# A change to a kernel

A Trainium2 kernel in raw Bass. Each change is traced through the code before it is run; then its result is given, and at the end why.

## The inputs

From the reference program:

~~~python
D_MODEL = 1024
BATCH = 1
SEQ = 512
DEPTH = 2
DIFF_HEADS = 4
DIFF_QK_DIM = 32
DIFF_V_DIM = 64
MLA_HEADS = 6
MLA_Q_RANK = 256
MLA_KV_RANK = 128
MLA_NOPE_DIM = 64
MLA_ROPE_DIM = 32
MLA_V_DIM = 64
DIL_HEADS = 6
DIL_HEAD_DIM = 64
DIL_PAIRS = ((128, 1), (512, 4), (2048, 16))
BAND_BLOCK = 64
Q_BLOCK = 128
ROPE_THETA = 10000.0
A_QK_WIDTH = DIFF_HEADS * 2 * DIFF_QK_DIM
A_WIDTH = DIFF_HEADS * DIFF_V_DIM
B_WIDTH = MLA_HEADS * MLA_V_DIM
C_WIDTH = DIL_HEADS * DIL_HEAD_DIM
MIX_WIDTH = A_WIDTH + B_WIDTH + C_WIDTH
IN_WIDTH = 2 * A_QK_WIDTH + A_WIDTH + MLA_Q_RANK + MLA_KV_RANK + MLA_ROPE_DIM + 3 * C_WIDTH
PEER_HEADS = 8
PEER_N_KEYS = 128
PEER_N_EXPERTS = PEER_N_KEYS * PEER_N_KEYS
PEER_QUERY_DIM = 256
PEER_HALF_DIM = PEER_QUERY_DIM // 2
PEER_TOPK = 16
PEER_CHUNK = 128
DEEPNORM_ALPHA = (2 * DEPTH) ** 0.25
DEEPNORM_BETA = (8 * DEPTH) ** -0.25
LN_EPS = 1e-5
NEG_INF = -1e30
kernel_name = 'hybrid_diff_mla_dilated_peer_encoder'
def setup_inputs(seed: int = 0) -> dict:
    key = jax.random.key(seed)
    ks = jax.random.split(key, 17)
    def nrm(k, shape, scale):
        return jax.random.normal(k, shape, jnp.float32) * scale
    L = DEPTH
    return {
        'x': nrm(ks[0], (BATCH, SEQ, D_MODEL), 1.0),
        'w_in': nrm(ks[1], (L, D_MODEL, IN_WIDTH), D_MODEL ** -0.5),
        'diff_lambda': nrm(ks[2], (L, 4, DIFF_QK_DIM), 0.1),
        'diff_subln_g': 1.0 + nrm(ks[3], (L, DIFF_V_DIM), 0.02),
        'mla_q_norm_g': 1.0 + nrm(ks[4], (L, MLA_Q_RANK), 0.02),
        'mla_kv_norm_g': 1.0 + nrm(ks[5], (L, MLA_KV_RANK), 0.02),
        'mla_w_uq': nrm(ks[6], (L, MLA_Q_RANK, MLA_HEADS * (MLA_NOPE_DIM + MLA_ROPE_DIM)), MLA_Q_RANK ** -0.5),
        'mla_w_ukv': nrm(ks[7], (L, MLA_KV_RANK, MLA_HEADS * (MLA_NOPE_DIM + MLA_V_DIM)), MLA_KV_RANK ** -0.5),
        'w_o': nrm(ks[8], (L, MIX_WIDTH, D_MODEL), MIX_WIDTH ** -0.5 * DEEPNORM_BETA),
        'ln1_g': 1.0 + nrm(ks[9], (L, D_MODEL), 0.02),
        'ln1_b': nrm(ks[10], (L, D_MODEL), 0.02),
        'peer_w_q': nrm(ks[11], (L, D_MODEL, PEER_HEADS * PEER_QUERY_DIM), D_MODEL ** -0.5),
        'peer_sub_keys': nrm(ks[12], (L, PEER_HEADS, 2, PEER_N_KEYS, PEER_HALF_DIM), PEER_HALF_DIM ** -0.5),
        'peer_u': nrm(ks[13], (L, PEER_N_EXPERTS, D_MODEL), D_MODEL ** -0.5),
        'peer_v': nrm(ks[14], (L, PEER_N_EXPERTS, D_MODEL), DEEPNORM_BETA),
        'ln2_g': 1.0 + nrm(ks[15], (L, D_MODEL), 0.02),
        'ln2_b': nrm(ks[16], (L, D_MODEL), 0.02),
    }
def setup_inputs(seed=0):
    import zlib
    import numpy as np
    out = dict(_drawn_inputs(seed))
    spreads = {}
    factors = {'diff_subln_g': 2.941, 'mla_q_norm_g': 5.79, 'mla_kv_norm_g': 5.149}
    for name, (base, spread) in spreads.items():
        noise = np.random.default_rng([zlib.crc32(name.encode()), seed]).standard_normal(out[name].shape)
        drawn = base * np.exp(spread * noise) if base else spread * noise
        out[name] = __import__('jax').numpy.asarray(drawn.astype(out[name].dtype))
    for name, factor in factors.items():
        out[name] = (out[name] * factor).astype(out[name].dtype)
    return out
~~~

## The kernel

This version passes the check below. Parts that the changes do not touch are left out, as marked.

~~~python
import math
from contextlib import ExitStack
import numpy as np
import concourse.bass as bass
from concourse import mybir
F32 = mybir.dt.float32
F32R = mybir.dt.float32r
U32 = mybir.dt.uint32
BF16 = mybir.dt.bfloat16
ALU = mybir.AluOpType
ACT = mybir.ActivationFunctionType
AX_X = mybir.AxisListType.X
ds = bass.ds
P = 128
L = 2
T = 512
D = 1024
TB = T // P
DC = D // P
# ... lines 20 to 23 left out
A_W, C_W = AH * ADV, CH * CDK
# ... lines 25 to 28 left out
COL_C = COL_KR + BROPE
IN_W = COL_C + 3 * C_W
UQ_W = BH * (BNOPE + BROPE)
UKV_W = BH * (BNOPE + BV)
PH, NK, TOPK = 8, 128, 16
NEXP = NK * NK
ALPHA = (2 * L) ** 0.25
LN_EPS = 1e-5
IN_G, IN_N = 8, IN_W // 8
O_G, O_N = 4, D // 4
W_PER = IN_G + O_G
JA, JB, JC = 2 * AH, BH, CH
JOBS = JA + JB + JC
DK = BNOPE + BROPE
VD = 64
MAPS = JOBS * TB
QB = 2 * PH
# ... lines 46 to 60 stand in the diff
NEG = -3.0e38
MASK_W = T + 3 * P
class Steps:
    def __init__(self, eng, sem):
        self.eng, self.sem, self.base, self.n = eng, sem, 0, 0
    def at(self, base):
        self.base, self.n = base, 0
    def done(self, ins):
        ins.then_inc(self.sem, 1)
        self.n += 1
    def wait(self):
        self.eng.wait_ge(self.sem, self.base + self.n)
    def wait_apart(self, waited):
        self.wait()
        self.eng.sem_inc(waited, 1)
def build(nc, a, out):
    ctx = ExitStack()
    base = (nc.sbuf_base + 63) // 64 * 64
    limit = nc.sbuf_usable_end
    class Region:
        def __init__(self, start):
            self.start, self.end = start, start
        def tile(self, name, shape, dt):
            size = int(np.prod(shape[1:])) * (2 if dt == BF16 else 4)
            t = nc.alloc_sbuf_tensor_at(name, list(shape), dt, offset=self.end)
            self.end += (size + 63) // 64 * 64
            assert self.end <= limit, (name, self.end, limit)
            return t
    keep = Region(base)
    x_tok = keep.tile("x_tok", [P, TB, D], F32)
    t_hi = keep.tile("t_hi", [P, DC, T], F32R)
    t_lo = keep.tile("t_lo", [P, DC, T], F32R)
    ident = keep.tile("ident", [P, P], F32)
    iota = keep.tile("iota", [P, P], F32)
# ... lines 95 to 109 left out
    mean_var = keep.tile("mean_var", [P, TB, 2], F32)
    ln_dev = keep.tile("ln_dev", [P, TB], F32)
    ln_inv = keep.tile("ln_inv", [P, TB], F32)
# ... lines 113 to 118 stand in the diff
    ln_rows = nc.alloc_sbuf_tensor_at("ln_rows", [P, 2, D], F32, offset=att.end)
    ln_rows_at = att.end
# ... lines 121 to 154 left out
    o_q = kv_b[:].rearrange("p t d -> p (t d)")[:, 0:TB * A_W].rearrange("p (t h d) -> p t h d", t=TB, h=AH)
    pr = Region(keep.end)
# ... lines 157 to 163 stand in the diff
    scores = pr.tile("scores", [P, UNITS, 2, NK], F32)
    tk = Region(pr.end)
    opt16 = tk.tile("opt16", [P, 2, TOPK, TOPK], BF16)
    wk = tk.tile("wk", [P, 2, NK], F32)
    wk2 = tk.tile("wk2", [P, 2, NK], F32)
    v16 = tk.tile("v16", [P, 2, TOPK], F32)
    x16 = tk.tile("x16", [P, 2, TOPK], U32)
    x16f = tk.tile("x16f", [P, 2, TOPK], F32)
    cand = tk.tile("cand", [P, TOPK, TOPK], F32)
    cand2 = tk.tile("cand2", [P, TOPK * TOPK], F32)
    c16 = tk.tile("c16", [P, TOPK], F32)
    ci = tk.tile("ci", [P, TOPK], U32)
    cab = tk.tile("cab", [P, 2, TOPK], U32)
    cabf = tk.tile("cabf", [P, 2, TOPK], BF16)
    eq = tk.tile("eq", [P, 2, TOPK, TOPK], F32)
    c_all = tk.tile("c_all", [P, UNITS, TOPK], F32)
    i_all = tk.tile("i_all", [P, 2, UNITS * TOPK], F32)
# ... lines 181 to 204 stand in the diff
    consts_set = sem("consts_set")
    s_lay = sem("s_lay")
    s_keys, s_ln = sem("s_keys"), sem("s_ln")
    s_wraw = [sem(f"s_wraw{s}") for s in range(2)]
    s_straw = [sem(f"s_straw{s}") for s in range(2)]
    s_gh = [sem(f"s_gh{s}") for s in range(2)]
    s_hst = [sem(f"s_hst{s}") for s in range(2)]
    s_gst = [sem(f"s_gst{s}") for s in range(2)]
    s_out = sem("s_out")
    tr_ps, tr_hi, tr_lo = sem("tr_ps"), sem("tr_hi"), sem("tr_lo")
# ... lines 215 to 223 left out
    lam_s, lam_e = sem("lam_s"), sem("lam_e")
    ln_var, ln_sd, ln_scaled, ln_norm, ln_done, ln_tail = (sem(n) for n in (
        "ln_var", "ln_sd", "ln_scaled", "ln_norm", "ln_done", "ln_tail"))
    st_h, st_used = sem("st_h"), sem("st_used")
    st_l = [sem(f"st_l{s}") for s in range(2)]
    pq_ready, sc_ps, sc_ev = sem("pq_ready"), sem("sc_ps"), sem("sc_ev")
    warm_done, gelu_done = sem("warm_done"), sem("gelu_done")
# ... lines 231 to 237 stand in the diff
    dve_step, pool_step = sem("dve_step"), sem("pool_step")
    def parts_of(g):
# ... lines 240 to 242 left out
    def _(sp):
        for dst, src in ((x_tok[:], a["x"]), (ident[:], a["ident"]), (iota[:], a["iota"])):
# ... lines 245 to 250 stand in the diff
            for s in range(2):
                w_load(s, s, a["w_in"][l, s])
# ... lines 253 to 286 left out
            with sp.Fori(0, EB // 2 - 2) as i:
                for s in range(2):
                    gelu_store(i, s)
                    st_load(i + QB // 2 + 2, s, a["peer_u"][l, 2 * i + 4 + s])
            for s in range(2):
# ... lines 292 to 305 stand in the diff
                sp.sem_inc(waited, 1)
            with sp.Fori(1, EB // 2) as i:
# ... lines 308 to 310 left out
        sp.wait_ge(ln_done, LN_D * 2 * L + LN_D)
        sp.wait_ge(ln_tail, 2 * L + 1)
# ... lines 313 to 315 left out
    def _(pool):
        step = Steps(pool, pool_step)
# ... lines 318 to 322 left out
        per = n_a * JA + 4 + n_b * JB + 2 + n_c * JC + n_mix + 2
        with pool.Fori(0, L) as l:
# ... lines 325 to 434 left out
            def norm_tail(u):
                xs = x_tok[:, TB - 1]
# ... lines 437 to 441 left out
                nc.gpsimd.tensor_tensor(xs, xs, ln_rows[:, 1], ALU.add).then_inc(ln_tail, 1)
            norm_tail(0)
            def rest_block(m, s):
                pool.wait_ge(st_h, ST_PER * l + 2 * m + s + 1)
                nc.gpsimd.tensor_tensor(st_lo[:, s].rearrange("p c f -> p (c f)"), st_raw[:, s],
                                        st_hi[:, s].rearrange("p c f -> p (c f)").bitcast(F32),
# ... lines 448 to 461 stand in the diff
        act.sem_inc(q_ev, PRIME)
        act.sem_inc(pt_act, 1)
        act.sem_inc(s_exp, PRIME)
        act.sem_inc(pj_act, 2 * PRIME)
        act.sem_inc(gelu_done, PRIME)
        act.sem_inc(sc_ev, PRIME)
# ... lines 468 to 473 left out
        with act.Fori(0, L) as l:
# ... lines 475 to 553 left out
            def round_block(m, s):
                act.wait_ge(s_straw[s], (ST_PER // 2 * l + m + 1) * 16)
                act.wait_ge(st_used, ST_PER * l + 2 * m + s + 1)
                nc.scalar.copy(st_hi[:, s].rearrange("p c f -> p (c f)"), st_raw[:, s]).then_inc(st_h, 1)
            round_block(0, 0)
            def deviation(u):
# ... lines 560 to 562 left out
                nc.scalar.activation(x_tok[:, TB - 1], x_tok[:, TB - 1], ACT.Identity, bias=ln_shift[:, TB - 1:TB],
                                     scale=ln_inv[:, TB - 1:TB]).then_inc(ln_norm, 1)
            deviation(0)
            round_chunks(2)
            def keep_query(f, s):
                act.wait_ge(st_used, ST_PER * l + f + 1 + PRIME)
                nc.scalar.copy(pq[:, s], ps[:, s]).then_inc(pq_ready, 1)
            def keep_scores(f, s):
                act.wait_ge(sc_ps, QB * l + f + 1)
                dst = scores[:].rearrange("p (t h) k n -> p t (h k) n", t=TB)[:, :, ds(f, 1), :]
                nc.scalar.copy(dst, ps[:, 2 + s].rearrange("p (t o n) -> p t o n", t=TB, o=1)).then_inc(sc_ev, 1)
            def gelu(m, s):
# ... lines 575 to 581 stand in the diff
                round_block(i + 1, 0)
                keep_query(2 * i + 1, 1)
                keep_scores(2 * i, 0)
                keep_scores(2 * i + 1, 1)
            def load_table(n):
# ... lines 587 to 624 stand in the diff
                with act.Fori(0, BODIES) as q:
                    stage_body(2 * w2 + 1, 1, q, True)
                with act.Fori(0, BODIES) as q:
                    stage_body(2 * w2 + 2, 0, q, True)
# ... lines 629 to 635 stand in the diff
                act.wait_ge(wt_f, EB * l + b + 1 + PRIME)
                act.wait_ge(st_used, ST_PER * l + QB + EB + b + 1)
                nc.scalar.copy(wt_hi[:, s], w_f[:, s]).then_inc(wt_h, 1)
# ... lines 639 to 646 left out
    def _(dve):
        step = Steps(dve, dve_step)
        dve.sem_inc(pj_dve, 2 * PRIME)
        dve.sem_inc(k_ev, PRIME)
        dve.sem_inc(pt_dve, 1)
        dve.sem_inc(s_min, PRIME)
# ... lines 653 to 664 stand in the diff
                for c in range(DC):
                    dve.wait_ge(tr_hi, DC * (3 * l + u) + c + 1)
                    nc.vector.tensor_tensor(t_lo[:, c], ps[:, c], t_hi[:, c].bitcast(F32),
                                            ALU.subtract).then_inc(tr_lo, 1)
            def rest_block(n):
                dve.wait_ge(st_h, ST_PER * l + n + 1)
                nc.vector.tensor_tensor(st_lo[:, 0].rearrange("p c f -> p (c f)"), st_raw[:, 0],
                                        st_hi[:, 0].rearrange("p c f -> p (c f)").bitcast(F32),
                                        ALU.subtract).then_inc(st_l[0], 1)
# ... lines 674 to 808 left out
            def layer_norm(u, at, last):
# ... lines 810 to 821 left out
                for tb in range(LN_D):
                    xs = x_tok[:, tb]
# ... lines 824 to 826 left out
                for tb in range(LN_D):
                    xs = x_tok[:, tb]
                    nc.vector.scalar_tensor_tensor(out=xs, in0=xs, scalar=ln_inv[:, tb:tb + 1], in1=ln_rows[:, 1],
                                                   op0=ALU.mult, op1=ALU.add).then_inc(ln_done, 1)
                assert step.n == n_ln
            layer_norm(0, at, last)
# ... lines 833 to 841 stand in the diff
            dve.sem_inc(waited, 1)
            def top16(sets):
                for values, idx, spare, src in sets:
                    step.done(nc.vector.max(values[:, 0:8], src))
                step.wait_apart(waited)
                for values, idx, spare, src in sets:
                    step.done(nc.vector.max_index(idx[:, 0:8], values[:, 0:8], src))
                    step.done(nc.vector.match_replace(spare, values[:, 0:8], src, NEG))
                step.wait_apart(waited)
                for values, idx, spare, src in sets:
                    step.done(nc.vector.max(values[:, 8:16], spare))
# ... lines 853 to 873 stand in the diff
                step.done(nc.vector.tensor_copy(cabf[:].rearrange("p a b -> p (a b)"),
                                                cab[:].rearrange("p a b -> p (a b)")))
                step.wait()
                ab = "p a b c -> p (a b) c"
                step.done(nc.vector.tensor_tensor(
# ... lines 879 to 892 stand in the diff
            nc.vector.tensor_tensor(c_all[:], c_all[:], c_top[:].unsqueeze(2).to_broadcast([P, UNITS, TOPK]),
                                    ALU.subtract).then_inc(gate_sub, 1)
            dve.wait_ge(gate_exp, l + 1)
            step.done(nc.vector.tensor_reduce(z_all[:, 0], e_all[:], AX_X, ALU.add))
            step.wait()
            step.done(nc.vector.reciprocal(z_all[:, 1], z_all[:, 0]))
# ... lines 899 to 951 stand in the diff
                    for half in range(2):
                        last = row_stats(tb - 1, half)
            layer_norm(1, at, last)
    @block.tensor
    def _(pe):
        pe.sem_inc(pj_ps, PRIME * TB)
        pe.sem_inc(qk_tr, PRIME)
# ... lines 959 to 965 stand in the diff
            nc.tensor.matmul(dst, lhs[0], rhs[0], start=first, stop=False)
            nc.tensor.matmul(dst, lhs[0], rhs[1], start=False, stop=False)
            return nc.tensor.matmul(dst, lhs[1], rhs[0], start=False, stop=last)
        with pe.Fori(0, L) as l:
            def turn(src, norms=None):
                for tb in range(TB):
# ... lines 972 to 975 left out
                    for c in range(DC):
                        last = nc.tensor.transpose(ps[:, c, tb * P:(tb + 1) * P], src[:, tb, c * P:(c + 1) * P],
# ... lines 978 to 1108 left out
            for k in range(O_G):
                if k >= 2:
                    pe.wait_ge(pj_res, TB * (O_G * l + k - 1))
# ... lines 1112 to 1123 stand in the diff
                pe.wait_ge(pq_ready, QB * l + f + 1)
                pe.wait_ge(sc_ev, QB * l + f + 1)
                for tb in range(TB):
                    rows = slice(tb * P, (tb + 1) * P)
                    last = nc.tensor.matmul(ps[:, 2 + s, tb * NK:(tb + 1) * NK], pq[:, s, rows],
                                            keys[:, ds(f, 1)].rearrange("p o n -> p (o n)"), start=True, stop=True)
# ... lines 1130 to 1136 stand in the diff
            with pe.Fori(1, QB // 2) as i:
# ... lines 1138 to 1172 stand in the diff
                pe.wait_ge(st_l[s], ST_PER // 2 * l + (QB + EB) // 2 + i + 1 + 1)
# ... lines 1174 to 1187 stand in the diff
                for s in range(2):
                    gather(i, s)
# ... lines 1190 to 1192 left out
def rope_table(width):
    half = width // 2
# ... lines 1195 to 1204 left out
def kernel(**inputs):
# ... lines 1206 to 1214 left out
    arrays = {
        "x": x["x"].reshape(TB, P, D).transpose(1, 0, 2),
        "ident": np.eye(P, dtype=np.float32),
        "iota": np.tile(np.arange(P, dtype=np.float32), (P, 1)),
# ... lines 1219 to 1225 left out
        "ln1": np.stack([x["ln1_g"], x["ln1_b"]], 1), "ln2": np.stack([x["ln2_g"], x["ln2_b"]], 1),
        "peer_w_q": columns(x["peer_w_q"], QB),
# ... lines 1228 to 1233 stand in the diff
    aps = {k[3:]: nc.dram_tensor(k, v.shape, mybir.dt.from_np(v.dtype), kind="ExternalInput").ap()
           for k, v in arrays.items()}
# ... lines 1236 to 1239 left out
~~~

## The check

Each version is built for the chip and then run in the instruction-level simulator with its race detector on. The run must end, and the outputs must be finite and agree with the reference within bounds. A version can fail by a data race, a semaphore race, a deadlock, NaN or inf, wrong values, a read of memory that it has not written, or a refusal by the build. The simulator fills memory that was never written with NaN and refuses most reads of bytes that still belong to an earlier tile.

## Change 1, to the kernel above

~~~diff
--- before.py
+++ after.py
@@ -46,15 +46,26 @@
 EB = NEXP // P
 ST_PER = QB + 2 * EB
 UNITS = TB * PH
-WIN, WIN_T = 8, T // 8
+SLOTS = PH * TOPK
+DB = TB - 1
+TN = T - P
+URING, VRING = 8, 4
+SPARSE_U0 = PH
+SPARSE_UN = SLOTS // URING
+ZONE_R, ZONE_B0, ZONE_BN = 4, 16, 18
+WIN, WIN_T = 6, TN // 6
 GRP = 4
 RING = 4
-BODY_T = 16
+OH_T = 16
+OH_G = OH_T // GRP
+BODY_T = 32
 GROUPS = BODY_T // GRP
 BODIES = WIN_T // BODY_T
+STORES = 2 * BODIES
 WIN_D = WIN // 2 - 1
 T_D = 2 * WIN_D * WIN_T
-assert IN_G * IN_N == IN_W and 2 * UNITS + 2 * WIN * BODIES == EB
+PRE = EB // 2 - WIN * BODIES
+assert IN_G * IN_N == IN_W and SPARSE_U0 + SPARSE_UN <= UNITS and EB == SLOTS
 PRIME = 2
 LN_D = TB - 1
 BIG = 1.0e30
@@ -113,6 +124,7 @@
     ln_shift = keep.tile("ln_shift", [P, TB], F32)
     eps = keep.tile("eps", [P, 1], F32)
     warm = keep.tile("warm", [P, 1], F32)
+    e_base = keep.tile("e_base", [P, 1], F32)
     att = Region(keep.end)
     h = att.tile("h", [P, TB, IN_W], F32)
     w_raw = att.tile("w_raw", [P, 2, DC * IN_N], F32)
@@ -157,7 +169,7 @@
     st_raw = pr.tile("st_raw", [P, 2, DC * P], F32)
     st_hi = pr.tile("st_hi", [P, 2, DC, P], F32R)
     st_lo = pr.tile("st_lo", [P, 2, DC, P], F32R)
-    h_out = pr.tile("h_out", [P, 2, T], F32)
+    h_out = pr.tile("h_out", [P, 2, TN], F32)
     shared = pr.end
     keys = pr.tile("keys", [P, QB, NK], F32)
     pq = pr.tile("pq", [P, 2, T], F32)
@@ -181,24 +193,36 @@
     e_all = tk.tile("e_all", [P, UNITS, TOPK], F32)
     c_top = tk.tile("c_top", [P, UNITS], F32)
     z_all = tk.tile("z_all", [P, 2, UNITS], F32)
+    sp_r = Region(tk.end)
+    idx_f = sp_r.tile("idx_f", [P, SLOTS], F32)
+    idx = sp_r.tile("idx", [P, SLOTS], U32)
+    idx_u = sp_r.tile("idx_u", [P, 2, URING], U32)
+    idx_v = sp_r.tile("idx_v", [P, 2, VRING], U32)
+    dot_8 = sp_r.tile("dot_8", [P, URING], F32)
+    dots = sp_r.tile("dots", [P, SLOTS], F32)
+    w_sp = sp_r.tile("w_sp", [P, SLOTS], F32)
     gb = Region(shared)
-    i_t = gb.tile("i_t", [P, 2, T], F32)
-    g_t = gb.tile("g_t", [P, T], F32)
-    oh_2 = gb.tile("oh_2", [P, BODY_T, P], F32)
-    oh_1 = gb.tile("oh_1", [P, BODY_T, P], F32)
-    iota_ps_bank, eq_bank = 6, 7
+    i_t = gb.tile("i_t", [P, 2, TN], F32)
+    g_t = gb.tile("g_t", [P, TN], F32)
+    oh_2 = gb.tile("oh_2", [P, OH_T, P], F32)
+    oh_1 = gb.tile("oh_1", [P, OH_T, P], F32)
+    iota_ps_bank = 6
+    vr = Region(shared)
+    v_row = vr.tile("v_row", [P, VRING, D], F32)
     vp = Region(ln_rows_at + 2 * D * 4)
     g_in = vp.tile("g_in", [P, 2, T_D], F32)
-    h_in = vp.tile("h_in", [P, 2, T], F32)
-    w_f = vp.tile("w_f", [P, 2, T], F32)
-    wt_hi = vp.tile("wt_hi", [P, 2, T], F32R)
-    wt_lo = vp.tile("wt_lo", [P, 2, T], F32R)
+    h_in = vp.tile("h_in", [P, 2, TN], F32)
+    w_f = vp.tile("w_f", [P, 2, TN], F32)
+    wt_hi = vp.tile("wt_hi", [P, 2, TN], F32R)
+    wt_lo = vp.tile("wt_lo", [P, 2, TN], F32R)
     ga = Region((limit - 2 * NK * WIN_T * 4) // 64 * 64)
     g_stage = ga.tile("g_stage", [P, 2, NK, WIN_T], F32)
-    assert vp.end <= ga.start and gb.end <= ln_rows_at + 2 * D * 4
+    u_at = (limit - URING * D * 4) // 64 * 64
+    u_row = nc.alloc_sbuf_tensor_at("u_row", [P, URING, D], F32, offset=u_at)
+    assert max(vp.end, sp_r.end) <= ga.start and vp.end <= tk.end and max(gb.end, vr.end) <= ln_rows_at and tk.end <= u_at
     ps = ctx.enter_context(nc.psum_tensor("ps", [P, 8, 512], F32))
     gates_d = nc.dram_tensor("gates_d", [EB, P, T_D], F32, kind="Internal").ap()
-    gelu_d = nc.dram_tensor("gelu_d", [EB, P, T], F32, kind="Internal").ap()
+    gelu_d = nc.dram_tensor("gelu_d", [EB, P, TN], F32, kind="Internal").ap()
     def sem(name):
         return ctx.enter_context(nc.semaphore(name))
     s_x = sem("s_x")
@@ -231,7 +255,11 @@
     gate_sub, gate_exp, gate_ready, sel_tr, sel_act = (sem(n) for n in (
         "gate_sub", "gate_exp", "gate_ready", "sel_tr", "sel_act"))
     oh_ready, g_tok, g_ev = sem("oh_ready"), sem("g_tok"), sem("g_ev")
-    eq_ready = sem("eq_ready")
+    idx_u_set, idx_v_set = sem("idx_u_set"), sem("idx_v_set")
+    idx_ready, u_dot, dots_kept, h_sp = sem("idx_ready"), sem("u_dot"), sem("dots_kept"), sem("h_sp")
+    w_ready, v_acc = sem("w_ready"), sem("v_acc")
+    s_urow = [sem(f"s_urow{r}") for r in range(URING)]
+    s_vrow = [sem(f"s_vrow{r}") for r in range(VRING)]
     wt_f, wt_h, wt_l = sem("wt_f"), sem("wt_h"), sem("wt_l")
     v_rows, ffn_done = sem("v_rows"), sem("ffn_done")
     waited = sem("waited")
@@ -245,6 +273,8 @@
             sp.dma_start(dst, src).then_inc(s_x, 16)
         with sp.Fori(0, L) as l:
             sp.wait_ge(st_used, ST_PER * l + PRIME)
+            sp.wait_ge(v_acc, SLOTS * l + 1)
+            sp.sem_inc(waited, 1)
             def w_load(n, s, src):
                 sp.wait_ge(wc_lo, W_PER * l + n + 1)
                 sp.dma_start(w_raw[:, s, 0:src.shape[1]], src).then_inc(s_wraw[s], 16)
@@ -292,14 +322,14 @@
                 gelu_store(EB // 2 - 2, s)
                 st_load((QB + EB) // 2, s, a["peer_v"][l, s])
             for s in range(2):
-                sp.wait_ge(s_gst[s], 16 * (BODIES * WIN_D * (l + 1) + 1))
+                sp.wait_ge(s_gst[s], 16 * (STORES * WIN_D * (l + 1) + 1))
                 sp.wait_ge(s_hst[s], 16 * (EB // 2 * l + 1 + 1))
                 sp.sem_inc(waited, 1)
             for s in range(2):
                 gated_load(0, s)
             for s in range(2):
                 gelu_store(EB // 2 - 1, s)
-            sp.wait_ge(g_tok, T // GRP * (l + 1) + GROUPS)
+            sp.wait_ge(g_tok, TN // GRP * (l + 1) + OH_G)
             sp.dma_start(ln_rows[:], a["ln2"][l].partition_broadcast(P)).then_inc(s_ln, 16)
             for s in range(2):
                 sp.wait_ge(s_hst[s], 16 * (EB // 2 * (l + 1) + 1))
@@ -448,14 +478,76 @@
                                         ALU.subtract).then_inc(st_l[s], 1)
             with pool.Fori(0, QB // 2 + 1) as m:
                 rest_block(m, 1)
-            with pool.Fori(QB // 2 + 1, QB // 2 + UNITS + 2) as m:
+            with pool.Fori(QB // 2 + 1, QB // 2 + ZONE_B0 // 2) as m:
                 for s in range(2):
                     rest_block(m, s)
-            with pool.Fori(QB // 2 + UNITS + 2, (QB + EB) // 2 + 1) as m:
+            def gather_rows(dst, number, table, landed):
+                nc.gpsimd.indirect_dma_start(
+                    out=dst, out_offset=None, in_=table,
+                    in_offset=bass.IndirectOffsetOnAxis(ap=number, axis=0)).then_inc(landed, 16)
+            def round_u(j, half, first=False):
+                nc.gpsimd.tensor_copy(idx_u[:, half], idx[:, ds(URING * j, URING)]).then_inc(idx_u_set, 1)
+                pool.wait_ge(idx_u_set, SPARSE_UN * l + j + 1)
+                pool.sem_inc(waited, 1)
+                for k in range(URING):
+                    if not first:
+                        pool.wait_ge(u_dot, SLOTS * l + URING * (j - 1) + k + 1)
+                        pool.sem_inc(waited, 1)
+                    gather_rows(u_row[:, k], idx_u[:, half, k:k + 1], a["peer_ur"], s_urow[k])
+                    yield k
+            def zone(z, rounds, done):
+                for r in rounds:
+                    for k in round_u(ZONE_R * z + r, r % 2):
+                        while done * ZONE_R * URING < (URING * r + k + 1) * ZONE_BN - ZONE_BN // 2:
+                            rest_block(z * (ZONE_BN // 2) + QB // 2 + (ZONE_B0 + done) // 2, done % 2)
+                            done += 1
+                assert done == ZONE_BN
+            pool.wait_ge(idx_ready, l + 1)
+            pool.sem_inc(waited, 1)
+            for k in round_u(0, 0, first=True):
+                pass
+            done = 0
+            while done * ZONE_R < ZONE_BN:
+                rest_block(QB // 2 + (ZONE_B0 + done) // 2, done % 2)
+                done += 1
+            zone(0, range(1, ZONE_R), done)
+            with pool.Fori(1, SPARSE_UN // ZONE_R) as z:
+                zone(z, range(ZONE_R), 0)
+            with pool.Fori(QB // 2 + (ZONE_B0 + SPARSE_UN // ZONE_R * ZONE_BN) // 2, (QB + EB) // 2 + 1) as m:
                 for s in range(2):
                     rest_block(m, s)
-            with pool.Fori((QB + EB) // 2 + 1, ST_PER // 2) as m:
-                rest_block(m, 1)
+            v_rows_all = a["peer_v"].rearrange("l b p d -> (l b p) d")
+            def numbers_v(g, half):
+                nc.gpsimd.tensor_copy(idx_v[:, half], idx[:, ds(VRING * g, VRING)]).then_inc(idx_v_set, 1)
+                pool.wait_ge(idx_v_set, SLOTS // VRING * l + g + 1)
+                pool.sem_inc(waited, 1)
+            def gather_v(g, half, k, first=False):
+                if not first:
+                    pool.wait_ge(v_acc, SLOTS * l + VRING * (g - 1) + k + 1 + 1)
+                    pool.sem_inc(waited, 1)
+                gather_rows(v_row[:, k], idx_v[:, half, k:k + 1], v_rows_all, s_vrow[k])
+            def rest_value(i, o):
+                if o % 4 != 0:
+                    rest_block(4 * i + (QB + EB) // 2 + (o + 2) // 2, o % 2)
+            pool.wait_ge(g_tok, TN // GRP * (l + 1) + OH_G)
+            pool.sem_inc(waited, 1)
+            numbers_v(0, 0)
+            for k in range(VRING):
+                gather_v(0, 0, k, first=True)
+            with pool.Fori(0, EB // 8 - 1) as i:
+                for part in range(2):
+                    g = 2 * i + 1 + part
+                    numbers_v(g, 1 - part)
+                    for k in range(VRING):
+                        rest_value(i, 4 * part + k)
+                        gather_v(g, 1 - part, k)
+            last_i = EB // 8 - 1
+            numbers_v(2 * last_i + 1, 1)
+            for k in range(VRING):
+                rest_value(last_i, k)
+                gather_v(2 * last_i + 1, 1, k)
+            rest_value(last_i, VRING)
+            rest_value(last_i, VRING + 1)
             norm_tail(1)
     @block.scalar
     def _(act):
@@ -575,7 +667,7 @@
                 b = 2 * m + s
                 act.wait_ge(st_used, ST_PER * l + QB + b + 1 + PRIME)
                 act.wait_ge(s_hst[s], (EB // 2 * l + m + 1) * 16)
-                nc.scalar.activation(h_out[:, s], ps[:, s], ACT.Gelu).then_inc(gelu_done, 1)
+                nc.scalar.activation(h_out[:, s], ps[:, s, 0:TN], ACT.Gelu).then_inc(gelu_done, 1)
             with act.Fori(0, QB // 2) as i:
                 round_block(i, 1)
                 keep_query(2 * i, 0)
@@ -587,38 +679,42 @@
                 act.wait_ge(warm_done, EB // 2 * l + n + 1)
                 nc.scalar.activation(warm[:], eps[:], ACT.Gelu).then_inc(warm_done, 1)
             round_block(QB // 2, 1)
-            with act.Fori(0, UNITS) as i:
+            with act.Fori(0, PRE) as i:
                 load_table(i)
                 for s in range(2):
                     gelu(i, s)
                     round_block(i + QB // 2 + 1, s)
+            act.wait_ge(dots_kept, SPARSE_UN * (l + 1))
+            nc.scalar.activation(dots[:], dots[:], ACT.Gelu).then_inc(h_sp, 1)
             act.wait_ge(gate_sub, l + 1)
             nc.scalar.activation(e_all[:], c_all[:], ACT.Exp).then_inc(gate_exp, 1)
-            load_table(UNITS)
-            gelu(UNITS, 0)
-            round_block(UNITS + QB // 2 + 1, 0)
+            load_table(PRE)
+            gelu(PRE, 0)
+            round_block(PRE + QB // 2 + 1, 0)
             for k in range(3):
                 act.wait_ge(sel_tr, 3 * l + k + 1)
-                nc.scalar.copy(g_t[:] if k == 2 else i_t[:, k], ps[:, 5 + k]).then_inc(sel_act, 1)
-            gelu(UNITS, 1)
-            round_block(UNITS + QB // 2 + 1, 1)
+                nc.scalar.copy(g_t[:] if k == 2 else i_t[:, k], ps[:, 5 + k, 0:TN]).then_inc(sel_act, 1)
+            gelu(PRE, 1)
+            round_block(PRE + QB // 2 + 1, 1)
             def keep_gates(sw, q, body, g):
-                act.wait_ge(g_tok, T // GRP * l + GROUPS * body + g + 1 + GROUPS)
+                act.wait_ge(g_tok, TN // GRP * l + GROUPS * body + g + 1 + OH_G)
                 nc.scalar.copy(g_stage[:, sw, :, ds(q * BODY_T + GRP * g, GRP)], parts_of(g)).then_inc(g_ev, 1)
             def stage_body(w, sw, q, store):
                 body = w * BODIES + q
-                load_table(body + UNITS + 1)
+                load_table(body + PRE + 1)
                 if store:
-                    n_q = NK // BODIES
-                    act.wait_ge(g_ev, T // GRP * l + WIN_T // GRP * w + RING)
-                    act.dma_start(gates_d[ds(q * n_q, n_q), :, ds(w * WIN_T - WIN_T, WIN_T)].rearrange("n p t -> p n t"),
-                                  g_stage[:, 1 - sw, ds(q * n_q, n_q)]).then_inc(s_gst[1 - sw], 16)
-                act.wait_ge(s_gst[sw], (BODIES * (WIN_D * l + (w - sw) // 2) + 1) * 16)
+                    n_q = NK // STORES
+                    act.wait_ge(g_ev, TN // GRP * l + WIN_T // GRP * w + RING)
+                    for part in range(2):
+                        n0 = q * 2 * n_q + part * n_q
+                        act.dma_start(gates_d[ds(n0, n_q), :, ds(w * WIN_T - WIN_T, WIN_T)].rearrange("n p t -> p n t"),
+                                      g_stage[:, 1 - sw, ds(n0, n_q)]).then_inc(s_gst[1 - sw], 16)
+                act.wait_ge(s_gst[sw], (STORES * (WIN_D * l + (w - sw) // 2) + 1) * 16)
                 for s in range(2):
                     for g in range(s * GROUPS // 2, (s + 1) * GROUPS // 2):
                         keep_gates(sw, q, body, g)
-                    gelu(body + UNITS + 1, s)
-                    round_block(body + UNITS + QB // 2 + 2, s)
+                    gelu(body + PRE + 1, s)
+                    round_block(body + PRE + QB // 2 + 2, s)
             with act.Fori(0, BODIES) as q:
                 stage_body(0, 0, q, False)
             with act.Fori(0, WIN_D) as w2:
@@ -629,7 +725,7 @@
             with act.Fori(0, BODIES - 1) as q:
                 stage_body(WIN - 1, 1, q, False)
             for g in range(GROUPS):
-                act.wait_ge(g_tok, T // GRP * (l + 1) - GROUPS + g + 1 + GROUPS)
+                act.wait_ge(g_tok, TN // GRP * (l + 1) - GROUPS + g + 1 + OH_G)
                 nc.scalar.copy(g_stage[:, 1, :, (BODIES - 1) * BODY_T + GRP * g:(BODIES - 1) * BODY_T + GRP * (g + 1)],
                                parts_of(g)).then_inc(g_ev, 1)
             def round_gated(b, s):
@@ -653,12 +749,13 @@
         dve.sem_inc(o_ev, PRIME)
         dve.sem_inc(st_l[0], 1)
         dve.sem_inc(wt_f, PRIME)
+        dve.sem_inc(v_acc, 1)
         dve.sem_inc(ln_done, LN_D)
-        dve.sem_inc(oh_ready, 1)
         nc.vector.memset(eps[:], LN_EPS).then_inc(consts_set, 1)
         nc.vector.memset(zeros[:], 0.0).then_inc(consts_set, 1)
-        n_pre, n_sub, n_ln, n_unit, n_gate = 4, 1, 2 + LN_D, 25, 4
-        per = n_pre + JOBS + n_sub + 2 * n_ln + 1 + UNITS * n_unit + n_gate
+        nc.vector.memset(e_base[:], 0.0)
+        n_pre, n_sub, n_ln, n_unit, n_top, n_idx, n_gate = 4, 1, 2 + LN_D, 25, 4, 2, 5
+        per = n_pre + JOBS + n_sub + 2 * n_ln + n_top + UNITS * n_unit + n_idx + n_gate
         with dve.Fori(0, L) as l:
             at = per * l
             def rest_chunks(u):
@@ -833,9 +930,15 @@
             at = at + n_ln
             rest_chunks(2)
             step.at(at)
-            step.done(nc.vector.tensor_copy(opt16[:].rearrange("p a b c -> p (a b) c"),
-                                            iota[:, 0:TOPK].unsqueeze(1).to_broadcast([P, 2 * TOPK, TOPK])))
-            at = at + 1
+            x_ps = ps[:, 4:6].rearrange("p b n -> p (b n)")
+            dve.wait_ge(tr_lo, DC * (3 * l + 3))
+            step.done(nc.vector.tensor_copy(x_ps, x_tok[:, 0]))
+            step.done(nc.vector.tensor_copy(opt16[:, 1], iota[:, 0:TOPK].unsqueeze(1).to_broadcast([P, TOPK, TOPK])))
+            step.done(nc.vector.tensor_scalar(idx_f[:, 0:TOPK], iota[:, 0:TOPK], float(TOPK), None, ALU.mult))
+            step.wait()
+            step.done(nc.vector.tensor_copy(opt16[:, 0], idx_f[:, 0:TOPK].unsqueeze(1).to_broadcast([P, TOPK, TOPK])))
+            assert step.n == n_top
+            at = at + n_top
             with dve.Fori(0, QB // 2) as i:
                 rest_block(2 * i + 2)
             dve.wait_ge(sc_ev, QB * (l + 1) + PRIME)
@@ -853,21 +956,50 @@
                 step.wait_apart(waited)
                 for values, idx, spare, src in sets:
                     step.done(nc.vector.max_index(idx[:, 8:16], values[:, 8:16], spare))
-            with dve.Fori(0, UNITS) as i:
-                step.at(at + n_unit * i)
+            def unit(i, between=None):
+                def fill(k):
+                    if between is not None:
+                        between(k)
                 step.done(nc.vector.tensor_copy(wk[:].rearrange("p a b -> p (a b)"),
                                                 scores[:, ds(i, 1)].rearrange("p u a b -> p (u a b)")))
+                fill(0)
                 step.wait_apart(waited)
-                top16([(v16[:, k], x16[:, k], wk2[:, k], wk[:, k]) for k in range(2)])
+                sets = [(v16[:, k], x16[:, k], wk2[:, k], wk[:, k]) for k in range(2)]
+                for k, (values, found, spare, src) in enumerate(sets):
+                    step.done(nc.vector.max(values[:, 0:8], src))
+                fill(1)
+                step.wait_apart(waited)
+                for values, found, spare, src in sets:
+                    step.done(nc.vector.max_index(found[:, 0:8], values[:, 0:8], src))
+                    step.done(nc.vector.match_replace(spare, values[:, 0:8], src, NEG))
+                step.wait_apart(waited)
+                for values, found, spare, src in sets:
+                    step.done(nc.vector.max(values[:, 8:16], spare))
+                fill(2)
+                step.wait_apart(waited)
+                for values, found, spare, src in sets:
+                    step.done(nc.vector.max_index(found[:, 8:16], values[:, 8:16], spare))
                 step.wait()
                 step.done(nc.vector.tensor_copy(x16f[:].rearrange("p a b -> p (a b)"),
                                                 x16[:].rearrange("p a b -> p (a b)")))
                 step.done(nc.vector.tensor_tensor(cand[:], v16[:, 0].unsqueeze(2).to_broadcast([P, TOPK, TOPK]),
                                                   v16[:, 1].unsqueeze(1).to_broadcast([P, TOPK, TOPK]), ALU.add))
+                fill(3)
                 step.wait_apart(waited)
-                top16([(c16, ci, cand2[:], cand[:].rearrange("p a b -> p (a b)"))])
+                sums = cand[:].rearrange("p a b -> p (a b)")
+                step.done(nc.vector.max(c16[:, 0:8], sums))
+                fill(4)
+                step.wait_apart(waited)
+                step.done(nc.vector.max_index(ci[:, 0:8], c16[:, 0:8], sums))
+                step.done(nc.vector.match_replace(cand2[:], c16[:, 0:8], sums, NEG))
+                step.wait_apart(waited)
+                step.done(nc.vector.max(c16[:, 8:16], cand2[:]))
+                fill(5)
+                step.wait_apart(waited)
+                step.done(nc.vector.max_index(ci[:, 8:16], c16[:, 8:16], cand2[:]))
+                fill(6)
                 step.wait()
-                step.done(nc.vector.tensor_scalar(cab[:, 0], ci[:], 4, None, ALU.logical_shift_right))
+                step.done(nc.vector.tensor_scalar(cab[:, 0], ci[:], TOPK * (TOPK - 1), None, ALU.bitwise_and))
                 step.done(nc.vector.tensor_scalar(cab[:, 1], ci[:], TOPK - 1, None, ALU.bitwise_and))
                 step.done(nc.vector.tensor_copy(c_all[:, ds(i, 1)], c16[:].unsqueeze(1)))
                 step.wait()
@@ -879,14 +1011,46 @@
                     eq[:].rearrange(ab), opt16[:].rearrange(ab),
                     cabf[:].rearrange("p a b -> p (a b)").unsqueeze(2).to_broadcast([P, 2 * TOPK, TOPK]),
                     ALU.is_equal))
+                fill(7)
                 step.wait()
                 step.done(nc.vector.tensor_tensor(
                     eq[:], eq[:], x16f[:].unsqueeze(2).to_broadcast([P, 2, TOPK, TOPK]), ALU.mult))
                 step.wait()
                 step.done(nc.vector.tensor_reduce(i_all[:, :, ds(i * TOPK, TOPK)], eq[:], AX_X, ALU.add))
                 step.wait()
+            with dve.Fori(0, SPARSE_U0) as i:
+                step.at(at + n_unit * i)
+                unit(i)
                 assert step.n == n_unit
-            at = at + n_unit * UNITS
+            at = at + n_unit * SPARSE_U0
+            step.at(at)
+            step.done(nc.vector.scalar_tensor_tensor(out=idx_f[:], in0=i_all[:, 0, 0:SLOTS], scalar=float(NK),
+                                                     in1=i_all[:, 1, 0:SLOTS], op0=ALU.mult, op1=ALU.add))
+            step.wait()
+            nc.vector.tensor_scalar(idx[:], idx_f[:], e_base[:, 0:1], None, ALU.add).then_inc(idx_ready, 1)
+            dve.wait_ge(idx_ready, l + 1)
+            step.done(nc.vector.tensor_scalar(e_base[:], e_base[:], float(NEXP), None, ALU.add))
+            assert step.n == n_idx
+            at = at + n_idx
+            with dve.Fori(0, SPARSE_UN) as j:
+                def row_dot(k):
+                    dve.wait_ge(s_urow[k], 16 * (SPARSE_UN * l + j + 1))
+                    nc.vector.tensor_tensor_reduce(out=u_row[:, k], in0=x_ps, in1=u_row[:, k], scale=1.0, scalar=0.0,
+                                                   op0=ALU.mult, op1=ALU.add,
+                                                   accum_out=dot_8[:, k:k + 1]).then_inc(u_dot, 1)
+                step.at(at + n_unit * j)
+                unit(j + SPARSE_U0, row_dot)
+                dve.wait_ge(u_dot, SLOTS * l + URING * (j + 1))
+                nc.vector.tensor_copy(dots[:, ds(URING * j, URING)], dot_8[:]).then_inc(dots_kept, 1)
+                dve.wait_ge(dots_kept, SPARSE_UN * l + j + 1)
+                dve.sem_inc(waited, 1)
+                assert step.n == n_unit
+            at = at + n_unit * SPARSE_UN
+            with dve.Fori(0, UNITS - SPARSE_U0 - SPARSE_UN) as j:
+                step.at(at + n_unit * j)
+                unit(j + SPARSE_U0 + SPARSE_UN)
+                assert step.n == n_unit
+            at = at + n_unit * (UNITS - SPARSE_U0 - SPARSE_UN)
             step.at(at)
             step.done(nc.vector.tensor_copy(c_top[:].unsqueeze(2), c_all[:, :, 0:1]))
             step.wait()
@@ -899,53 +1063,74 @@
             step.wait()
             nc.vector.tensor_tensor(e_all[:], e_all[:], z_all[:, 1].unsqueeze(2).to_broadcast([P, UNITS, TOPK]),
                                     ALU.mult).then_inc(gate_ready, 1)
+            dve.wait_ge(gate_ready, l + 1)
+            dve.wait_ge(h_sp, l + 1)
+            dve.sem_inc(waited, 1)
+            step.done(nc.vector.tensor_tensor(w_sp[:], dots[:], e_all[:, 0:PH].rearrange("p u k -> p (u k)"), ALU.mult))
             dve.wait_ge(sel_act, 3 * (l + 1))
             iota_ps = ps[:, iota_ps_bank, 0:P]
             step.done(nc.vector.tensor_copy(iota_ps, iota[:]))
             step.wait_apart(waited)
             assert step.n == n_gate
             at = at + n_gate
-            eq_ps = ps[:, eq_bank].rearrange("p (t n) -> p t n", t=GRP)
             steps_n = iota_ps.unsqueeze(1).to_broadcast([P, GRP, P])
             with dve.Fori(0, WIN * BODIES) as body:
                 for g in range(GROUPS):
-                    def chosen(k):
-                        return i_t[:, k, ds(body * BODY_T + GRP * g, GRP)].unsqueeze(2).to_broadcast([P, GRP, P])
-                    dve.wait_ge(oh_ready, T // GRP * l + GROUPS * body + g + 1)
+                    r = g % OH_G
+                    t0 = body * BODY_T + GRP * g
+                    dve.wait_ge(g_tok, TN // GRP * l + GROUPS * body + g + 1)
                     dve.sem_inc(waited, 1)
-                    nc.vector.tensor_tensor(eq_ps, steps_n, chosen(0), ALU.is_equal).then_inc(eq_ready, 1)
-                    dve.wait_ge(g_tok, T // GRP * l + GROUPS * body + g + 1)
-                    dve.sem_inc(waited, 1)
-                    nc.vector.tensor_tensor(oh_2[:, GRP * g:GRP * (g + 1)], steps_n, chosen(1), ALU.is_equal)
-                    dve.wait_ge(eq_ready, T // GRP * l + GROUPS * body + g + 1)
-                    gates = g_t[:, ds(body * BODY_T + GRP * g, GRP)]
-                    nc.vector.tensor_tensor(oh_1[:, GRP * g:GRP * (g + 1)], eq_ps,
-                                            gates.unsqueeze(2).to_broadcast([P, GRP, P]), ALU.mult).then_inc(oh_ready, 1)
+                    nc.vector.tensor_tensor(oh_2[:, GRP * r:GRP * (r + 1)], steps_n,
+                                            i_t[:, 1, ds(t0, GRP)].unsqueeze(2).to_broadcast([P, GRP, P]), ALU.is_equal)
+                    for k in range(GRP):
+                        last = nc.vector.tensor_scalar(oh_1[:, GRP * r + k], iota_ps, i_t[:, 0, ds(t0 + k, 1)],
+                                                       g_t[:, ds(t0 + k, 1)], ALU.is_equal, ALU.mult)
+                    last.then_inc(oh_ready, 1)
+            acc = ps[:, 6:8].rearrange("p b n -> p (b n)")
+            dve.wait_ge(oh_ready, TN // GRP * (l + 1))
+            dve.sem_inc(waited, 1)
+            nc.vector.memset(acc, 0.0).then_inc(w_ready, 1)
+            dve.wait_ge(w_ready, l + 1)
+            dve.sem_inc(waited, 1)
             def gated(b, s):
                 i = (b - s) // 2
                 dve.wait_ge(s_gh[s], (EB // 2 * l + i + 1) * 32)
-                dve.wait_ge(g_ev, T // GRP * (l + 1) + RING)
+                dve.wait_ge(g_ev, TN // GRP * (l + 1) + RING)
                 nc.vector.tensor_tensor(w_f[:, s, 0:T_D], g_in[:, s], h_in[:, s, 0:T_D], ALU.mult)
                 nc.vector.tensor_tensor(
-                    w_f[:, s, T_D:T].rearrange("p (w o t) -> p w o t", w=2, o=1), g_stage[:, :, ds(b, 1), :],
-                    h_in[:, s, T_D:T].rearrange("p (w o t) -> p w o t", w=2, o=1), ALU.mult).then_inc(wt_f, 1)
+                    w_f[:, s, T_D:TN].rearrange("p (w o t) -> p w o t", w=2, o=1), g_stage[:, :, ds(b, 1), :],
+                    h_in[:, s, T_D:TN].rearrange("p (w o t) -> p w o t", w=2, o=1), ALU.mult).then_inc(wt_f, 1)
                 dve.wait_ge(wt_h, EB * l + b + 1)
                 nc.vector.tensor_tensor(wt_lo[:, s], w_f[:, s], wt_hi[:, s].bitcast(F32), ALU.subtract).then_inc(wt_l, 1)
+            def add_row(b, r):
+                dve.wait_ge(s_vrow[r], 16 * (SLOTS // VRING * l + (b - r) // VRING + 1))
+                dve.wait_ge(v_acc, SLOTS * l + b + 1)
+                dve.sem_inc(waited, 1)
+                nc.vector.scalar_tensor_tensor(out=acc, in0=v_row[:, r], scalar=w_sp[:, ds(b, 1)], in1=acc,
+                                               op0=ALU.mult, op1=ALU.add).then_inc(v_acc, 1)
+            def four(b, size):
+                for k in range(size):
+                    gated(b + k + 1, (k + 1) % 2)
+                    if k == 0:
+                        rest_block(QB + EB + b + 2)
+                    add_row(b + k, k)
             gated(0, 0)
-            with dve.Fori(0, EB // 2 - 1) as i:
-                gated(2 * i + 1, 1)
-                rest_block(2 * i + QB + EB + 2)
-                gated(2 * i + 2, 0)
-            gated(EB - 1, 1)
+            with dve.Fori(0, EB // 4 - 1) as i:
+                four(4 * i, 4)
+            four(EB - 4, 3)
+            add_row(EB - 1, VRING - 1)
             for tb in range(TB + 1):
                 if tb < TB:
-                    if tb < TB - 1:
-                        dve.wait_ge(v_rows, (TB - 1) * l + tb + 1)
+                    if tb == 0:
+                        dve.wait_ge(v_acc, SLOTS * (l + 1) + 1)
+                    elif tb < TB - 1:
+                        dve.wait_ge(v_rows, (DB - 1) * l + tb)
                     else:
                         dve.wait_ge(st_used, ST_PER * (l + 1) + PRIME)
                     xs = x_tok[:, tb]
+                    total = acc if tb == 0 else ps[:, 2 * tb - 2:2 * tb].rearrange("p b n -> p (b n)")
                     nc.vector.scalar_tensor_tensor(
-                        out=xs, in0=xs, scalar=ALPHA, in1=ps[:, 2 * tb:2 * tb + 2].rearrange("p b n -> p (b n)"),
+                        out=xs, in0=xs, scalar=ALPHA, in1=total,
                         op0=ALU.mult, op1=ALU.add).then_inc(ffn_done, 1)
                 if tb > 0:
                     dve.wait_ge(ffn_done, TB * l + tb)
@@ -959,7 +1144,7 @@
         pe.sem_inc(pt_ps, PRIME)
         pe.sem_inc(pv_done, PRIME)
         pe.sem_inc(st_used, PRIME)
-        pe.sem_inc(g_tok, GROUPS)
+        pe.sem_inc(g_tok, OH_G)
         pe.wait_ge(s_x, 3 * 16)
         pe.wait_ge(consts_set, 2)
         def product(dst, lhs, rhs, first, last):
@@ -1112,12 +1297,12 @@
                 group(IN_G + k, k % 2, O_N, 1 if k == 0 else None)
             turn(x_tok, 2 * l + 1)
             pe.wait_ge(s_keys, 16 * (l + 1))
-            def stationary(m, s, dst, operand=None):
+            def stationary(m, s, dst, rows, operand=None):
                 pe.wait_ge(st_l[s], ST_PER // 2 * l + m + 1 + 1)
                 for c in range(DC):
                     if operand is not None:
                         split_chunk(operand, c)
-                    last = product(dst, (st_hi[:, s, c], st_lo[:, s, c]), (t_hi[:, c], t_lo[:, c]), c == 0,
+                    last = product(dst, (st_hi[:, s, c], st_lo[:, s, c]), (t_hi[:, c, rows], t_lo[:, c, rows]), c == 0,
                                    c == DC - 1)
                 last.then_inc(st_used, 1)
             def key_scores(f, s):
@@ -1130,7 +1315,7 @@
                 last.then_inc(sc_ps, 1)
             def query_pair(i, operand=None):
                 for s in range(2):
-                    stationary(i, s, ps[:, s], operand if s == 0 else None)
+                    stationary(i, s, ps[:, s], slice(0, T), operand if s == 0 else None)
                 for s in range(2):
                     key_scores(2 * i + s, s)
             query_pair(0, 2)
@@ -1138,35 +1323,35 @@
                 query_pair(i)
             def experts(m, s):
                 pe.wait_ge(gelu_done, EB * l + 2 * m + s + 1)
-                stationary(m + QB // 2, s, ps[:, s])
-            with pe.Fori(0, UNITS) as i:
+                stationary(m + QB // 2, s, ps[:, s, 0:TN], slice(P, T))
+            with pe.Fori(0, PRE) as i:
                 for s in range(2):
                     experts(i, s)
-            experts(UNITS, 0)
+            experts(PRE, 0)
             pe.wait_ge(gate_ready, l + 1)
             for k in range(3):
                 src = e_all[:].rearrange("p u k -> p (u k)") if k == 2 else i_all[:, k]
-                for tb in range(TB):
-                    last = nc.tensor.transpose(ps[:, 5 + k, tb * P:(tb + 1) * P], src[:, tb * P:(tb + 1) * P], ident[:])
+                for d in range(DB):
+                    last = nc.tensor.transpose(ps[:, 5 + k, d * P:(d + 1) * P], src[:, (d + 1) * P:(d + 2) * P], ident[:])
                 last.then_inc(sel_tr, 1)
-            experts(UNITS, 1)
+            experts(PRE, 1)
             def spread(body, g):
-                pe.wait_ge(g_ev, T // GRP * l + GROUPS * body + g + 1)
-                pe.wait_ge(oh_ready, T // GRP * l + GROUPS * body + g + 1 + 1)
+                pe.wait_ge(g_ev, TN // GRP * l + GROUPS * body + g + 1)
+                pe.wait_ge(oh_ready, TN // GRP * l + GROUPS * body + g + 1)
                 for k in range(GRP):
-                    last = nc.tensor.matmul(ps[:, 2 + g % RING, k * P:(k + 1) * P], oh_2[:, GRP * g + k],
-                                            oh_1[:, GRP * g + k], start=True, stop=True)
+                    last = nc.tensor.matmul(ps[:, 2 + g % RING, k * P:(k + 1) * P], oh_2[:, GRP * (g % OH_G) + k],
+                                            oh_1[:, GRP * (g % OH_G) + k], start=True, stop=True)
                 last.then_inc(g_tok, 1)
             with pe.Fori(0, WIN * BODIES - 1) as body:
                 for g in range(GROUPS):
                     spread(body, g)
                     if g % (GROUPS // 2) == 1:
-                        experts(body + UNITS + 1, g // (GROUPS // 2))
+                        experts(body + PRE + 1, g // (GROUPS // 2))
             for g in range(GROUPS):
                 spread(WIN * BODIES - 1, g)
             pe.wait_ge(gelu_done, EB * (l + 1) + PRIME)
-            pe.wait_ge(g_ev, T // GRP * (l + 1) + RING)
-            for bank in range(8):
+            pe.wait_ge(g_ev, TN // GRP * (l + 1) + RING)
+            for bank in range(2 * DB):
                 nc.tensor.matmul(ps[:, bank], zeros_bf[:, 0:P], zeros_bf[:, 0:T], start=True, stop=True,
                                  skip_group_check=True)
             def gather(i, s, final=False):
@@ -1174,14 +1359,14 @@
                 pe.wait_ge(wt_l, EB * l + 2 * i + s + 1)
                 v_hi = st_hi[:, s].rearrange("p c f -> p (c f)")
                 v_lo = st_lo[:, s].rearrange("p c f -> p (c f)")
-                for tb in range(TB):
-                    rows = slice(tb * P, (tb + 1) * P)
+                for d in range(DB):
+                    rows = slice(d * P, (d + 1) * P)
                     for w, v in ((wt_hi, v_hi), (wt_hi, v_lo), (wt_lo, v_hi)):
                         for half in range(2):
-                            last = nc.tensor.matmul(ps[:, 2 * tb + half], w[:, s, rows],
+                            last = nc.tensor.matmul(ps[:, 2 * d + half], w[:, s, rows],
                                                     v[:, half * 512:(half + 1) * 512], start=False, stop=True,
                                                     skip_group_check=True)
-                    if final and tb < TB - 1:
+                    if final and d < DB - 1:
                         last.then_inc(v_rows, 1)
                 last.then_inc(st_used, 1)
             with pe.Fori(0, EB // 2 - 1) as i:
@@ -1228,6 +1413,7 @@
         "peer_keys": x["peer_sub_keys"].transpose(0, 4, 1, 2, 3).reshape(L, P, QB, NK),
         "peer_u": x["peer_u"].reshape(L, EB, P, DC, P).transpose(0, 1, 4, 3, 2).reshape(L, EB, P, DC * P),
         "peer_v": x["peer_v"].reshape(L, EB, P, D),
+        "peer_ur": x["peer_u"].reshape(L * NEXP, D),
     }
     nc = bacc.Bacc("TRN2", target_bir_lowering=False, num_devices=1)
     arrays = {f"in_{k}": np.ascontiguousarray(v) for k, v in arrays.items()}
~~~

### Trace

1. The diff, hunk by hunk.
- Constants: SLOTS=128, DB=3, TN=384, URING=8, VRING=4, SPARSE_U0=8, SPARSE_UN=16, WIN=6, WIN_T=64, OH_G=4, BODY_T=32, GROUPS=8, BODIES=2, STORES=4, WIN_D=2, T_D=256, PRE=52.
- SBUF: adds `e_base`, `sp_r` tiles, `v_row`, `u_row`; shrinks `h_out`, `i_t`, `g_t` and the vp tiles. DRAM `gelu_d` and `gates_d` shrink. Semaphores added: idx, u, v and w ones, `dots_kept` and `h_sp`.
- SP: a `v_acc` wait at layer start; new `s_gst` and `g_tok` counts.
- Pool: row gathers interleaved with `rest_block`, for u and then v.
- ACT: gelu over TN columns, gelu of `dots`, stores in two parts.
- DVE: `x_ps` in banks 4-5, units with row dots, indices, new one-hots, `acc` in banks 6-7, `add_row`.
- PE: experts on tokens 128..511, three transposed blocks, banks 0..5 for values.
- Host: `peer_ur`.

2. Addresses relative to keep.end. `h` is 37376 bytes and `w_raw` 18688, so ln_rows_at=56064 and vp starts at 64256. pr: three 8192-byte tiles plus `h_out` 3072 give shared=27648; keys 8192, pq 4096 and scores 32768 give 72704. tk adds 16448, to 89152. sp_r adds 512+512+64+64+64+512+512=2240, to 91392. gb ends at 27648+3072+1536+8192+8192=48640; vr at 44032; vp at 64256+2048+4×3072=78592. The asserts on gb, vr and vp hold. `sp_r.end <= ga.start` needs the size of keep, whose lines 95 to 109 are left out, so that total cannot be formed.

3. Step counts. One unit: 1+2+4+2+2+2+1+2+1+1+3+1+1+1+1=25, equal to `n_unit`. The opening block has 4, the index block 2, and the gate block c_top, reduce, reciprocal, w_sp and iota, so 5. The Fori trips are 8+16+8=32. `fill(0)` to `fill(7)` call `row_dot` for all eight k.

4. Are banks 4 and 5 free for `x_ps`? The copy follows `dve.wait_ge(tr_lo, DC * (3 * l + 3))`, so all turn banks have been read. Key scores use 2-3 and experts 0-1. The transposes into 5, 6, 7 come after `pe.wait_ge(gate_ready, l + 1)`, later in DVE order than every dot. Spreads use 2..5 and need `oh_ready`, behind `sel_act`. The dot takes one PSUM tensor (`x_ps`) and one SBUF tensor, within the Trainium skill's PSUM rule of one tensor input from PSUM for VectorE.

5. Index chain. Units 0..7 are token block 0. idx = 128·i1+i2+e_base; `e_base` is 0, then 16384 in layer 1, so the maximum is 32767, exact in fp32. Is `e_base` read before its memset lands? Many step waits on later DVE instructions separate them, and the update follows `dve.wait_ge(idx_ready, l + 1)`. Options 0,16,..,240 are exact in bf16 and match `bitwise_and` with 240.

6. U ring. Round j waits `u_dot >= 128l+8(j-1)+k+1`. For j=1, k=0 the value is 1, the first dot. For j=15, k=7 it is 120. `idx_u` half j%2 is rewritten at round j; round j-1 had waited for all dots of round j-2, and each dot waited on `s_urow[k]`, so those gathers have landed. One DMA is in flight per `s_urow` semaphore. `dot_8` is reused after the `dots_kept` wait.

7. Pool block coverage. m=9..15 covers n=18..31. Zone 0 starts at n=32; five blocks follow round 0, and the `done` test gives 18 at r=3, k=7 (17×32=544 < 567, 18×32=576 is not). Four zones reach n=103; m=52..72 covers 104..145. The index is continuous.

8. Can ACT, Pool and DVE deadlock here? ACT stops at `dots_kept` after its PRE loop, having rounded through n=121. The zones need only 103. PE experts in the PRE loop need n=119, which Pool reaches without waiting for the last dots. DVE in the units waits for Pool alone. No cycle. `gate_sub` comes later on DVE than all `dots_kept`, agreeing with ACT's order.

9. One-hots. `g_tok` is primed by 4, so group G waits for group G-4's matmul before reusing slot G%4. `oh_ready` loses its prime and PE's `+1` goes too. First trip: DVE waits 1 ≤ 4 and PE waits `oh_ready` 1. Last: DVE waits 96(l+1), PE the same. PE calls experts at g=1 and g=5, with halves 0 and 1; m runs 53..63. ACT keeps groups 0..3, then gelu half 0; spreads 2 and 3 follow experts half 0, which need only earlier gelu. `parts_of` is left out; its bank choice for g=4..7 is not visible.

10. Stores. Windows 0..3, two bodies and two parts each: 4 per window, 8 per slot and layer, which is what SP waits for. n0 takes 0, 32, 64, 96. Reusing slot 0 at w=2 waits for (4+1)×16, window 0's four stores, the extra 16 being the same prime as before. Windows 4 and 5 stay in `g_stage`, filling columns 256..383 of `w_f`.

11. Value blocks. Pool's `rest_value` covers n=146+8i+o for o not divisible by 4; DVE covers 146+4i. The last Pool block is 146+120+5=271 and DVE's last is 270: all of ST_PER=272. Two engines increment `st_l[0]`; can 148 count in place of 146? `round_block` for 148 needs `st_used` at 149, so block 146 was consumed after its own `st_l`. Ordered.

12. V ring. Gather of row c+4 waits for `v_acc` 128l+c+2: prime 1 plus rows 0..c. `idx_v` halves alternate, and the previous group's waits prove group g-2 landed. `v_row` overlays i_t, g_t and the one-hots; `pool.wait_ge(g_tok, TN // GRP * (l + 1) + OH_G)` follows all matmuls, hence all DVE reads. The next layer's `w_raw` at 37376 overlaps `v_row`; SP waits `v_acc >= 128l+1`. DVE at `add_row(c)` needs a gather preceded on Pool by rest of value c-2 and `v_acc` of c-4, both obtainable. No cycle.

13. `acc`. The memset waits `oh_ready` 96(l+1), after every iota read; PE zeroes only 0..5. Each addition waits for the preceding one. Its inputs are SBUF `v_row`, SBUF scalar and one PSUM tensor. Does `w_sp` arrive in time? `step.wait_apart` after the iota copy covers it, and it reads `dots` after `h_sp`. Final reads: tb=0 waits `v_acc` 128(l+1)+1; tb=1,2 wait `v_rows` 2l+1, 2l+2; tb=3 waits `st_used`.

14. `u_row` overlaps `g_stage` slot 1. ACT writes that slot only behind `g_tok`, so after all dots. Layer 1 gathers wait `idx_ready`, after layer 0's last gated read and after SP's store waits. PE output slices `rows` 128..511 match d=0..2 in the gather.

15. Weighing. No count, overlay or order has failed. Uncertain points are the unformed space total and the hidden body of `parts_of`. The riskiest new access is the v gather over the one-hot buffers, closed by Pool's `g_tok` wait. The forecast is that the version passes.

Verdict before the run: it passes the check (chance of passing: 77 in 100).

### Result

The version passed the check. It also gave the right result on a Trainium2 chip.

## Why change 1 passed

A near version failed with a data race:

~~~text
RaceCondition: Single-core race (core 0)
READ(dots_136) without proper synchronization with prior op WRITE(dots_136) which is DVE instruction #1266, but this READ is only synchronized with DVE instructions through #1263.
Prior Instruction I-6563 : DVE TensorCopy out=[dt.float32@dots_136_set:R[DVE_tmp_6568][[128, 128], [1, 8]]] in=[dt.float32@dot_8_135_set:[[8, 128], [1, 8]]]  update:S[dve_step]++1
Current Instruction I-4170 : ACT Activation wait:S[u_dot]>=R[Activation_tmp_4167] out=[dt.float32@dots_136_set:[[128, 128], [1, 128]]] in=[dt.float32@dots_136_set:[[128, 128], [1, 128]], 0, 1, 0] func=ActivationFunctionType.Gelu  update:S[h_sp]++1
~~~

From that version to this one (the hunks that bear on the fault; 7 others are left out):

~~~diff
--- before.py
+++ after.py
@@ -254,5 +256,6 @@
         "gate_sub", "gate_exp", "gate_ready", "sel_tr", "sel_act"))
     oh_ready, g_tok, g_ev = sem("oh_ready"), sem("g_tok"), sem("g_ev")
-    idx_ready, u_dot, h_sp = sem("idx_ready"), sem("u_dot"), sem("h_sp")
+    idx_u_set, idx_v_set = sem("idx_u_set"), sem("idx_v_set")
+    idx_ready, u_dot, dots_kept, h_sp = sem("idx_ready"), sem("u_dot"), sem("dots_kept"), sem("h_sp")
     w_ready, v_acc = sem("w_ready"), sem("v_acc")
     s_urow = [sem(f"s_urow{r}") for r in range(URING)]
@@ -650,5 +685,5 @@
                     gelu(i, s)
                     round_block(i + QB // 2 + 1, s)
-            act.wait_ge(u_dot, SLOTS * (l + 1))
+            act.wait_ge(dots_kept, SPARSE_UN * (l + 1))
             nc.scalar.activation(dots[:], dots[:], ACT.Gelu).then_inc(h_sp, 1)
             act.wait_ge(gate_sub, l + 1)
@@ -720,5 +756,5 @@
         nc.vector.memset(e_base[:], 0.0)
         n_pre, n_sub, n_ln, n_unit, n_top, n_idx, n_gate = 4, 1, 2 + LN_D, 25, 4, 2, 5
-        per = n_pre + JOBS + n_sub + 2 * n_ln + n_top + UNITS * n_unit + n_idx + SPARSE_UN + n_gate
+        per = n_pre + JOBS + n_sub + 2 * n_ln + n_top + UNITS * n_unit + n_idx + n_gate
         with dve.Fori(0, L) as l:
             at = per * l
@@ -1003,11 +1039,12 @@
                                                    op0=ALU.mult, op1=ALU.add,
                                                    accum_out=dot_8[:, k:k + 1]).then_inc(u_dot, 1)
-                step.at(at + (n_unit + 1) * j)
+                step.at(at + n_unit * j)
                 unit(j + SPARSE_U0, row_dot)
                 dve.wait_ge(u_dot, SLOTS * l + URING * (j + 1))
-                step.done(nc.vector.tensor_copy(dots[:, ds(URING * j, URING)], dot_8[:]))
-                step.wait()
-                assert step.n == n_unit + 1
-            at = at + (n_unit + 1) * SPARSE_UN
+                nc.vector.tensor_copy(dots[:, ds(URING * j, URING)], dot_8[:]).then_inc(dots_kept, 1)
+                dve.wait_ge(dots_kept, SPARSE_UN * l + j + 1)
+                dve.sem_inc(waited, 1)
+                assert step.n == n_unit
+            at = at + n_unit * SPARSE_UN
             with dve.Fori(0, UNITS - SPARSE_U0 - SPARSE_UN) as j:
                 step.at(at + n_unit * j)
~~~

The easiest place to break is the handoff of `dots` from VectorE to ScalarE. `row_dot` signals `u_dot` when it has filled one column of `dot_8`. The values reach `dots` only through the later `tensor_copy`. ScalarE then runs Gelu in place over all 128 columns. What keeps this right is `.then_inc(dots_kept, 1)` on the copy and `act.wait_ge(dots_kept, SPARSE_UN * (l + 1))` before the Gelu. Sixteen copies per layer give the threshold 16(l+1).

The near version waited on `u_dot` at `SLOTS * (l + 1)`, while its copy signalled `dve_step`. The message names that pair: I-6563, the TensorCopy into `dots_136`, updates `dve_step`. I-4170, the Gelu, waits on `u_dot` and is synchronized only through DVE instruction #1263, while the copy is #1266. The last dot can therefore satisfy the wait before the last eight columns are copied.

The rule comes from the message and the code: a consumer on another engine must wait on an increment that covers the instruction writing its bytes. In-order issue on VectorE does not extend an earlier dot's increment to a later copy. Moving the copy off `dve_step` also explains why `n_unit + 1` became `n_unit` and why `per` lost `SPARSE_UN`.

The trace in hindsight. The recounts of steps 2, 3, 6, 7, 9, 10, 11 and 12 agree with the code. The outcome rested on the broad tracing of steps 6 to 14, but the handoff that broke the near version was never closed. Step 6 uses `dots_kept` only for reuse of `dot_8`, step 8 only for deadlock, and step 13 covers only VectorE's read of `dots` after `h_sp`. Step 15 names the v gather as riskiest instead. Steps 2 and 9 left the full space total and `parts_of` open on left-out lines. The pass settles that the build found space and that the bank choice raised no error in this check.

To carry over. When a change inserts a copy between a producer and a consumer on another engine, check that the consumer waits on an increment that covers the copy itself, not only the instruction that fed it.
